# A change to a kernel

A Trainium2 kernel in Tile for eight cores. Each change is traced through the code before it is run; then its result is given, and at the end why.

## The inputs

From the reference program:

~~~python
D_MODEL = 1024
BATCH = 1
SEQ = 512
DEPTH = 2
D_MIX = D_MODEL
LRU_WIDTH = D_MIX // 2
LRU_BLOCKS = 8
LRU_BLOCK = LRU_WIDTH // LRU_BLOCKS
LRU_CONV = 4
LRU_C = 8.0
RET_HEADS = 4
RET_WIDTH = D_MIX // 4
RET_HEAD_DIM = RET_WIDTH // RET_HEADS
RET_CHUNK = 128
ROPE_BASE = 10000.0
HG_HEADS = 4
HG_WIDTH = D_MIX // 4
HG_HEAD_DIM = HG_WIDTH // HG_HEADS
HG_CHUNK = 64
IN_SPLITS = [LRU_WIDTH, LRU_WIDTH] + [RET_WIDTH] * 4 + [HG_WIDTH] * 4
IN_COLS = sum(IN_SPLITS)
D_FF = ((8 * D_MODEL // 3 + 255) // 256) * 256
FFN_CONV = 3
NORM_EPS = 1e-6
kernel_name = "hymba_style_rglru_retention_hgrn2_convffn"
_drawn_inputs = setup_float32
def setup_float32(seed: int = 0) -> dict:
    key = jax.random.key(0)
    ks = jax.random.split(key, 24)
    f32 = jnp.float32
    nrm = lambda k, shape, s: jax.random.normal(k, shape, f32) * s
    u = jax.random.uniform(ks[9], (DEPTH, LRU_WIDTH), f32, 0.9, 0.999)
    a0 = u ** (1.0 / LRU_C)
    lam = jnp.log(a0) - jnp.log1p(-a0)
    return {
        "x": nrm(ks[0], (BATCH, SEQ, D_MODEL), 1.0),
        "norm1_w": 1.0 + nrm(ks[1], (DEPTH, D_MODEL), 0.02),
        "w_in": nrm(ks[2], (DEPTH, D_MODEL, IN_COLS), D_MODEL ** -0.5),
        "lru_conv_w": nrm(ks[3], (DEPTH, LRU_CONV, LRU_WIDTH), LRU_CONV ** -0.5),
        "lru_conv_b": nrm(ks[4], (DEPTH, LRU_WIDTH), 0.01),
        "lru_wa": nrm(ks[5], (DEPTH, LRU_BLOCKS, LRU_BLOCK, LRU_BLOCK), LRU_BLOCK ** -0.5),
        "lru_ba": nrm(ks[6], (DEPTH, LRU_WIDTH), 0.01),
        "lru_wx": nrm(ks[7], (DEPTH, LRU_BLOCKS, LRU_BLOCK, LRU_BLOCK), LRU_BLOCK ** -0.5),
        "lru_bx": nrm(ks[8], (DEPTH, LRU_WIDTH), 0.01),
        "lru_lambda": lam,
        "ret_norm_w": 1.0 + nrm(ks[10], (DEPTH, RET_WIDTH), 0.02),
        "hg_lower_bounds": nrm(ks[11], (DEPTH, HG_WIDTH), 0.5),
        "hg_norm_w": 1.0 + nrm(ks[12], (DEPTH, HG_WIDTH), 0.02),
        "w_out": nrm(ks[13], (DEPTH, D_MIX, D_MODEL), D_MIX ** -0.5),
        "norm2_w": 1.0 + nrm(ks[14], (DEPTH, D_MODEL), 0.02),
        "ffn_w_up": nrm(ks[15], (DEPTH, D_MODEL, 2 * D_FF), D_MODEL ** -0.5),
        "ffn_conv_w": nrm(ks[16], (DEPTH, FFN_CONV, 2 * D_FF), FFN_CONV ** -0.5),
        "ffn_conv_b": nrm(ks[17], (DEPTH, 2 * D_FF), 0.01),
        "ffn_w_down": nrm(ks[18], (DEPTH, D_FF, D_MODEL), D_FF ** -0.5),
        "final_norm_w": 1.0 + nrm(ks[19], (D_MODEL,), 0.02),
    }
def setup_float32(seed=0):
    import zlib
    import numpy as np
    out = dict(_drawn_inputs(seed))
    spreads = {}
    factors = {'lru_ba': 64.0,
     'lru_bx': 64.0,
     'ret_norm_w': 6.514,
     'hg_lower_bounds': 2.922,
     'hg_norm_w': 6.799,
     'norm2_w': 2.776,
     'ffn_conv_b': 5.553,
     'final_norm_w': 8.037,
     'lru_conv_b': 4.355}
    for name, (base, spread) in spreads.items():
        noise = np.random.default_rng([zlib.crc32(name.encode()), seed]).standard_normal(out[name].shape)
        drawn = base * np.exp(spread * noise) if base else spread * noise
        out[name] = __import__('jax').numpy.asarray(drawn.astype(out[name].dtype))
    for name, factor in factors.items():
        out[name] = (out[name] * factor).astype(out[name].dtype)
    return out
def setup_inputs():
    return {k: jnp.asarray(v).astype(jnp.bfloat16) for k, v in setup_float32(0).items()}
~~~

## The kernel

This version passes the check below. Parts that the changes do not touch are left out, as marked.

~~~python
import numpy as np
import ml_dtypes
import concourse.bass as bass
from concourse import mybir
BF = mybir.dt.bfloat16
F32 = mybir.dt.float32
U16 = mybir.dt.uint16
A = mybir.AluOpType
AF = mybir.ActivationFunctionType
X = mybir.AxisListType.X
S = 512
HS = 256
D = 1024
DFF = 2816
FC = DFF // 8
FT = [(0, 128), (128, 128), (256, 96)]
EPS = 1e-6
GROUPS = [list(range(8))]
LEVELS = [1, 2, 4, 8, 16, 32]
GELU_C = 0.7978845608028654
EXPECT = 1500
MANUAL = {mybir.EngineType.PE, mybir.EngineType.Activation, mybir.EngineType.DVE, mybir.EngineType.Pool}
def input_shard_spec():
    eight = ("core_a", "core_b", "hbm")
    return {
        "w_out": (None, None, eight),
        "ffn_w_down": (None, eight, None),
    }
def _bf(a):
    return np.ascontiguousarray(a.astype(ml_dtypes.bfloat16))
def _rope_tables():
    inv = 10000.0 ** (-np.arange(0, 64, 2, dtype=np.float64) / 64)
    ang = np.arange(S, dtype=np.float64)[None, :] * inv[:, None]
    cos, sin = np.cos(ang), np.sin(ang)
    base = np.concatenate([cos, cos, -sin, sin], axis=0)
    out = np.zeros((4, 128, 2, S), np.float64)
    t = np.arange(S, dtype=np.float64)
    for h in range(4):
        lg = np.log1p(-(2.0 ** (-5.0 - h)))
        out[h, :, 0] = base * np.exp(t * lg)
        out[h, :, 1] = base * np.exp(-t * lg) * (64.0 ** -0.5)
    return _bf(out.reshape(4 * 128, 2 * S))
def _level_masks():
    m = np.arange(128)[:, None]
    n = np.arange(64)[None, :]
    out = np.zeros((128, len(LEVELS), 64), np.uint16)
    for i, s in enumerate(LEVELS):
        out[:, i] = ((m // (2 * s)) == (n // s)) & ((m % (2 * s)) < s)
    return out.reshape(128, -1)
def _consts():
    eye = np.eye(128)
    tri = np.triu(np.ones((128, 128)))
    stk = np.concatenate([np.eye(64), np.eye(64)], 0)
    return _bf(np.concatenate([eye, tri, np.ones((128, 128)), tri, stk], axis=1))
def kernel(tc, ins, outs):
    nc = tc.nc
    out = outs[0]
    PE, DVE, ACT, POOL, SP = nc.tensor, nc.vector, nc.scalar, nc.gpsimd, nc.sync
    c_cst = nc.inline_tensor(_consts(), name="c_cst")
    c_msk = nc.inline_tensor(_level_masks(), name="c_msk")
    c_rope = nc.inline_tensor(_rope_tables(), name="c_rope")
    with tc.sbuf_pool(name="const", bufs=1) as cp, tc.sbuf_pool(name="recv", bufs=1) as rp:
        spid = SP.partition_id()
        apid = POOL.partition_id()
        pid = nc.partition_id()
        o64 = (spid % 4) * 64
        o128 = (spid % 4) * 128
        own = spid * 128
        hbase = spid * 64 + 1024 + (spid // 4) * 768
        fg = spid * FC
        xr = cp.tile([128, 4, D], BF, name="xr")
        def load_x(i):
            SP.dma_start(out=xr[:, i, :], in_=ins["x"][0, i * 128:(i + 1) * 128, :])
        load_x(0)
        load_x(1)
        cst = cp.tile([128, 576], BF, name="cst")
        ACT.dma_start(out=cst[:], in_=c_cst[:])
        ident, pmask, ones, stk = cst[:, 0:128], cst[:, 128:512], cst[:, 256:384], cst[:, 512:576]
        ao64 = (apid % 4) * 64
        ao128 = (apid % 4) * 128
        aown = apid * 128
        nrow = cp.tile([8, 128], BF, name="nrow")
        ACT.dma_start(out=nrow[:], in_=ins["norm1_w"][0].rearrange("(k p) -> k p", p=128))
        prow = cp.tile([25, 128], BF, name="prow")
        POOL.memset(prow[:], 0.0)
        aid = ACT.partition_id()
        cid128 = (aid % 4) * 128
        ACT.dma_start(out=prow[0:8, :], in_=ins["lru_conv_w"][:, :, bass.ds(cid128, 128)].rearrange("l k c -> (l k) c"))
        wA, wL, wo1, wo2, wu, wd = [], [], [], [], [], []
        for l in range(2):
            wA.append(cp.tile([128, 8, 4, 64], BF, name=f"wA{l}"))
            wL.append(cp.tile([128, 8, 2, 128], BF, name=f"wL{l}"))
            wo1.append(cp.tile([128, 4, 128], BF, name=f"wo1{l}"))
            wo2.append(cp.tile([128, 4, 128], BF, name=f"wo2{l}"))
            wu.append(cp.tile([128, 8, 2, FC], BF, name=f"wu{l}"))
            wd.append(cp.tile([128, 3, D], BF, name=f"wd{l}"))
        frow = cp.tile([16, FC], BF, name="frow")
        xown = cp.tile([128, 4, 128], BF, name="xown")
        pc = cp.tile([128, 25], F32, name="pc")
        pn = cp.tile([128, 8], F32, name="pn")
        fp = cp.tile([128, 3, 16], F32, name="fp")
        mhalf = cp.tile([128, 4], F32, name="mhalf")
        POOL.memset(mhalf[:], -0.5)
        R = {}
        for h in range(2):
            R["y1", h] = rp.tile([128, 8, HS], BF, name=f"y1a{h}")
            R["y2", h] = rp.tile([128, 12, HS], BF, name=f"y2a{h}")
            R["m", h] = rp.tile([128, 8, 260], BF, name=f"rm{h}")
            R["d", h] = rp.tile([128, 8, HS], BF, name=f"rd{h}")
            R["n", h] = rp.tile([128, 8, 260], BF, name=f"rn{h}")
        def program(arm, cc, wp, pm, pl_, pf_, px):
            keys = [(a, l, h) for l in range(2) for a in ("y1", "y2", "m", "d", "x") for h in range(2)]
            sems = dict(zip(keys, cc.sems))
            def psm(name="psm"):
                return pm.tile([128, 512], F32, name=name, tag="m")
            def psf(name="psf"):
                return pf_.tile([128, 512], F32, name=name, tag="f")
            def psx(name="psx"):
                return px.tile([128, 512], F32, name=name, tag="x")
            def w(shape, dt, name, bufs=1, tag=None):
                return wp.tile(shape, dt, name=name, tag=tag or name, bufs=bufs)
            def load_lru(l):
                for j in range(2):
                    SP.dma_start(out=wL[l][:, :, j, :], in_=ins["w_in"][l][:, bass.ds(o128 + j * 512, 128)].rearrange("(k p) c -> p k c", p=128))
            def load_head(l, order):
                for j in order:
                    SP.dma_start(out=wA[l][:, :, j, :], in_=ins["w_in"][l][:, bass.ds(hbase + j * 256, 64)].rearrange("(k p) c -> p k c", p=128))
            def load_out(l):
                wo = ins["w_out"][l]
                SP.dma_start(out=wo1[l][:], in_=wo[0:512, :].rearrange("(k p) c -> p k c", p=128))
                SP.dma_start(out=wo2[l][0:64], in_=wo[512:768, :].rearrange("(k p) c -> p k c", p=64))
                SP.dma_start(out=wo2[l][64:128], in_=wo[768:1024, :].rearrange("(k p) c -> p k c", p=64))
            def load_ffn(l):
                u = ins["ffn_w_up"][l]
                for k0 in range(0, 8, 4):
                    for j in range(2):
                        SP.dma_start(out=wu[l][:, k0:k0 + 4, j, :],
                                     in_=u[k0 * 128:(k0 + 4) * 128, bass.ds(fg + j * DFF, FC)].rearrange("(k p) c -> p k c", p=128))
                d = ins["ffn_w_down"][l]
                for i, (r0, rn) in enumerate(FT):
                    SP.dma_start(out=wd[l][0:rn, i, :], in_=d[r0:r0 + rn, :])
            if arm == 0:
                load_lru(0)
                load_head(0, (0, 1))
# ... lines 145 to 148 left out
                POOL.memset(wbd[:], 0.0)
                for j, nm in enumerate(("lru_wa", "lru_wx")):
                    for b in range(2):
                        SP.dma_start(out=wbd[b * 64:(b + 1) * 64, :, j, b * 64:(b + 1) * 64],
                                     in_=ins[nm][:, bass.ds((spid % 4) * 2 + b, 1), :, :].rearrange("l o i j -> i (l o) j"))
                rope = w([128, 2, S], BF, "rope")
                SP.dma_start(out=rope[:], in_=c_rope[bass.ds(o128, 128), :].rearrange("p (a t) -> p a t", a=2))
            else:
                load_head(0, (1, 0, 2, 3))
                load_x(2)
                load_x(3)
                msk = w([128, len(LEVELS), 64], U16, "msk")
                SP.dma_start(out=msk[:], in_=c_msk[:].rearrange("p (a t) -> p a t", a=len(LEVELS)))
            load_out(0)
            SP.dma_start(out=xown[:], in_=ins["x"][0, :, bass.ds(own, 128)].rearrange("(i p) c -> p i c", p=128))
            for j in range(2):
                SP.dma_start(out=frow[j * 6:j * 6 + 6, :], in_=ins["ffn_conv_w"][:, :, bass.ds(fg + j * DFF, FC)].rearrange("l k c -> (l k) c"))
                SP.dma_start(out=frow[12 + j * 2:14 + j * 2, :], in_=ins["ffn_conv_b"][:, bass.ds(fg + j * DFF, FC)])
            load_ffn(0)
            def transposed_bf(tile):
                return tile[:].bitcast(BF)
            pt = psm("ppn")
            PE.transpose(transposed_bf(pt)[:, 0:8], nrow[:], ident[0:8, 0:8])
            DVE.tensor_copy(pn[:], transposed_bf(pt)[:, 0:8])
            if arm == 0:
                for r, nm in ((8, "lru_conv_b"), (10, "lru_ba"), (12, "lru_bx"), (14, "lru_lambda")):
                    POOL.dma_start(out=prow[r:r + 2, :], in_=ins[nm][:, bass.ds(ao128, 128)])
                POOL.dma_start(out=prow[23:25, 0:64], in_=ins["ret_norm_w"][:, bass.ds(ao64, 64)])
            else:
                for hh in range(2):
                    POOL.dma_start(out=prow[21:23, hh * 64:(hh + 1) * 64], in_=ins["hg_lower_bounds"][:, bass.ds(ao64, 64)])
                POOL.dma_start(out=prow[23:25, 64:128], in_=ins["hg_norm_w"][:, bass.ds(ao64, 64)])
            def chan_params():
                for r, nm in ((16, "norm1_w"), (18, "norm2_w")):
                    POOL.dma_start(out=prow[r:r + 2, :], in_=ins[nm][:, bass.ds(aown, 128)])
                POOL.dma_start(out=prow[20:21, :], in_=ins["final_norm_w"][bass.ds(aown, 128)].rearrange("(o c) -> o c", o=1))
                pt = psm("ppc")
                PE.transpose(transposed_bf(pt)[:, 0:25], prow[:], ident[0:25, 0:25])
                DVE.tensor_copy(pc[:], transposed_bf(pt)[:, 0:25])
            def ffn_params():
                for i, (r0, rn) in enumerate(FT):
                    pt = psx("pfp")
                    PE.transpose(transposed_bf(pt)[0:rn, 0:16], frow[:, r0:r0 + rn], ident[0:16, 0:16])
                    DVE.tensor_copy(fp[0:rn, i, :], transposed_bf(pt)[0:rn, 0:16])
                    if arm == 0:
                        DVE.tensor_scalar(fp[0:rn, i, 6:12], fp[0:rn, i, 6:12], 0.5, None, A.mult)
                        DVE.tensor_scalar(fp[0:rn, i, 14:16], fp[0:rn, i, 14:16], 0.5, None, A.mult)
            nwh = w([128, 2], F32, "nwh")
            if arm == 0:
                tiny = w([128, 1], F32, "tiny")
                POOL.memset(tiny[:], 1e-30)
# ... lines 200 to 203 left out
            else:
                fA = w([128, 2], F32, "fA")
                fB = w([128, 2], F32, "fB")
                kB = w([128, 2], F32, "kB")
                nkB = w([128, 2], F32, "nkB")
                hd = w([128, 1], F32, "hd")
                POOL.memset(fA[:], 0.5)
                POOL.memset(fB[:], 0.5)
                xks = []
                for h in range(2):
                    xks.append([w([128, 128], BF, f"xk{h}{i}") for i in range(7)])
            def consts():
                DVE.tensor_scalar(nwh[:], pc[:, 23:25], 0.5, None, A.mult)
                lam = pc[:, 14:16]
                if arm == 0:
                    DVE.tensor_scalar(hb[:], pc[:, 10:14], 0.5, None, A.mult)
                    DVE.tensor_scalar(t_a[:], lam, -1.0, None, A.mult)
                    DVE.tensor_tensor(t_a[:], t_a[:], lam, A.max)
                    ACT.activation(t_y[:], t_a[:], AF.Exp, scale=-1.0)
                    yield
                    DVE.tensor_scalar(t_u[:], t_y[:], 1.0, None, A.add)
                    ACT.activation(t_b[:], t_u[:], AF.Ln)
                    DVE.tensor_scalar(t_u[:], t_u[:], -1.0, None, A.add)
                    DVE.tensor_scalar(t_e[:], t_u[:], 0.0, None, A.is_equal)
                    DVE.tensor_scalar(t_u[:], t_u[:], 2.0 ** -24, None, A.max)
                    DVE.reciprocal(t_u[:], t_u[:])
                    DVE.tensor_scalar(t_a[:], lam, -1.0, 0.0, A.mult, A.max)
                    yield
                    DVE.tensor_tensor(t_b[:], t_b[:], t_u[:], A.mult)
                    DVE.tensor_tensor(t_b[:], t_b[:], t_e[:], A.add)
                    DVE.tensor_tensor(t_b[:], t_b[:], t_y[:], A.mult)
                    DVE.tensor_tensor(t_b[:], t_b[:], t_a[:], A.add)
                    DVE.tensor_scalar(chalf[:], t_b[:], -4.0, None, A.mult)
                    DVE.tensor_scalar(nchalf[:], t_b[:], 4.0, None, A.mult)
                else:
                    DVE.tensor_tensor(hd[:], pc[:, 22:23], pc[:, 21:22], A.subtract)
                    ACT.activation(hd[:], hd[:], AF.Tanh, scale=0.5)
                    DVE.tensor_scalar(fA[:, 1:2], hd[:], 0.25, 0.75, A.mult, A.add)
                    DVE.tensor_scalar(fB[:, 1:2], hd[:], -0.25, 0.25, A.mult, A.add)
                    DVE.tensor_scalar(kB[:], fB[:], 0.5, None, A.mult)
                    DVE.tensor_scalar(nkB[:], fB[:], -0.5, None, A.mult)
                    for h in range(2):
                        for t in xks[h]:
                            POOL.memset(t[:], 0.0)
                yield
            hm = {}
            hf = {}
            xres = {}
            xm = {}
            vv = {}
            qk = {}
            hprev = {}
            wq2 = {}
            for l in range(2):
                if arm == 0:
                    wq2[l] = w([128, 8, 2, 128], BF, f"wq2{l}")
            def prep_head(l):
                if arm == 0:
                    for j in range(2):
                        POOL.tensor_copy(wq2[l][:, :, j, 0:64], wA[l][:, :, j, :])
                        POOL.tensor_copy(wq2[l][:, :, j, 64:96], wA[l][:, :, j, 32:64])
                        POOL.tensor_copy(wq2[l][:, :, j, 96:128], wA[l][:, :, j, 0:32])
            def new_h(key, h):
                t = w([128, 8, 260 if h else HS], BF, f"h{key}{h}")
                return t
            def body(t, h):
                return t[:, :, 4:260] if h else t[:, :, :]
            def halo(cur, prev):
                POOL.tensor_copy(cur[:, :, 0:4], prev[:, :, 252:256])
            def rsqrt_rows(dst, ssq, inv_n, n):
                POOL.tensor_scalar(dst, ssq, inv_n, EPS, A.mult, A.add)
                POOL.tensor_tensor(dst, dst, mhalf[:, 0:n], A.pow)
            def norm0(h):
                ss = w([128, 2], F32, "ss0", 2)
                jk = w([128, D], BF, "junk0", 2, "ot")
                jk2 = w([128, D], BF, "junk1", 2, "ot")
                ACT.activation(jk[:], xr[:, 2 * h, :], AF.Square, accum_out=ss[:, 0:1])
                DVE.scalar_tensor_tensor(jk2[:], xr[:, 2 * h + 1, :], 1.0, xr[:, 2 * h + 1, :], A.mult, A.mult, accum_out=ss[:, 1:2])
                rs = w([128, 2], F32, "rs0", 2)
                rsqrt_rows(rs[:], ss[:], 1.0 / D, 2)
                dg = w([128, 2, 128], BF, "dg0", 2)
                for i in range(2):
                    DVE.tensor_scalar(dg[:, i, :], ident, rs[:, i:i + 1], None, A.mult)
                t = new_h("m", h)
                hm[0, h] = t
                b = body(t, h)
                yield
                for k in range(0, 8, 2):
                    pt = psf("pt0")
                    for kk in range(2):
                        for i in range(2):
                            PE.matmul(pt[:, kk * 256 + i * 128:kk * 256 + (i + 1) * 128], xr[:, 2 * h + i, (k + kk) * 128:(k + kk + 1) * 128], dg[:, i, :], start=True, stop=True)
                    ACT.activation(b[:, k, :], pt[:, 0:256], AF.Copy, scale=pn[:, k:k + 1])
                    DVE.tensor_scalar(b[:, k + 1, :], pt[:, 256:512], pn[:, k + 1:k + 2], None, A.mult)
                    if k == 6 and h:
                        halo(t, hm[0, 0])
                    yield
            def res0(h):
                pt = psx("ptr")
                ptb = transposed_bf(pt)
                for i in range(2):
                    PE.transpose(ptb[:, i * 128:(i + 1) * 128], xown[:, 2 * h + i, :], ident)
                xres[0, h] = w([128, HS], F32, f"xres{h}")
                DVE.tensor_copy(xres[0, h][:], ptb[:, 0:256])
            def weigh(x, wcol, h):
                snd = w([128, 260], BF, "snd", 2)
                o = 0 if h else 4
                sq = w([128, HS], BF, "sq", 2)
                ACT.activation(sq[:], x[:], AF.Square)
                DVE.tensor_scalar(snd[:, o:o + 256], x[:], wcol, None, A.mult)
                return snd, sq
            def row_sums(snd, sq, h):
                so = 256 if h else 0
                pq = psx("pq")
                for i in range(2):
                    PE.matmul(pq[:, i:i + 1], sq[:, i * 128:(i + 1) * 128], ones[:, 0:1], start=True, stop=True)
                DVE.tensor_copy(snd[:, so:so + 4].bitcast(F32), pq[:, 0:2])
            def gather(src, dst, key):
                inc = cc.remote_dma_broadcast_einops(dst, src, remote_sem=sems[key], repeat="R p f -> S p R f")
                cc.wait_inc(sems[key], inc, acquire=[dst], expected_ns=EXPECT)
            def row_scale(rcv, h):
                so = 256 if h else 0
                ssq = w([128, 2], F32, "ssq", 2)
                DVE.tensor_reduce(ssq[:], rcv[:, :, so:so + 4].bitcast(F32).rearrange("p r i -> p i r"), X, A.add)
                rs = w([128, 2], F32, "rs", 2)
                rsqrt_rows(rs[:], ssq[:], 1.0 / D, 2)
                return rs
            def norm_x(rcv, h, store, key, idx, prev, after=None):
# ... lines 332 to 335 left out
                for i in range(2):
                    DVE.tensor_scalar(dg[:, i, :], ident, rs[:, i:i + 1], None, A.mult)
                pr = psx("pr")
                PE.matmul(pr[:, 0:256], ones, dg[:].rearrange("p i c -> p (i c)"), start=True, stop=True)
                rsb = w([128, HS], BF, "rsb", 2)
# ... lines 341 to 345 left out
                def part(eng, k0, n):
                    eng.tensor_tensor(b[:, k0:k0 + n, :], rcv[:, k0:k0 + n, o:o + 256], rsb[:].unsqueeze(1).to_broadcast([128, n, HS]), A.mult)
# ... lines 348 to 357 left out
            def send_y(l, h, y1, y2):
                s1, s2 = sems["y1", l, h], sems["y2", l, h]
                dst1 = R["y1", h]
                if arm == 0:
                    cc.remote_dma_broadcast_einops(dst1[:], y1[:], remote_sem=s1, repeat="R p f -> S p R f")
                dst2 = R["y2", h]
                r = slice(arm * 64, arm * 64 + 64)
                slot = 0 if arm else 4
                inc = cc.remote_dma_broadcast_einops(dst2[r, slot:slot + 8, :], y2[r, :], remote_sem=s2, repeat="R p f -> S p R f")
                cc.wait_inc(s2, inc, acquire=[dst2[:, 4:8, :]], expected_ns=EXPECT)
                cc.wait_inc(s1, 8, acquire=[dst1[:, 0:4, :]])
            def vg(l, h):
                b = body(hm[l, h], h)
                if h == 0:
                    vv[l] = w([128, 4, 64], BF, "v", 2)
                pvg = psm("pvg")
                for i in range(2):
                    for k in range(8):
# ... lines 376 to 378 left out
                tg = w([128, 2, 64], F32, "tg", 2)
                ACT.activation(tg[:], g[:, :, 1, :], AF.Tanh, scale=0.5)
                sg = w([128, 2, 64], F32, "sg", 2)
                DVE.scalar_tensor_tensor(sg[:], tg[:], 1.0, g[:, :, 1, :], A.add, A.mult)
                return sg
            def head_norm(pov):
                oss = w([128, 2], F32, "oss", 2)
                osq = w([128, 2, 64], F32, "osq", 2)
                for i in range(2):
                    ACT.activation(osq[:, i, :], pov[:, i * 64:(i + 1) * 64], AF.Square, accum_out=oss[:, i:i + 1])
                ors = w([128, 2], F32, "ors", 2)
                rsqrt_rows(ors[:], oss[:], 1.0 / 64, 2)
                return ors
            def head_out(l, pov, sg, ors):
                yb = w([128, 2, 64], BF, "yb", 2)
                py = psm("py")
                pyb = transposed_bf(py)
                r = slice(arm * 64, arm * 64 + 64)
                for i in range(2):
                    DVE.scalar_tensor_tensor(yb[:, i, :], pov[:, i * 64:(i + 1) * 64], ors[:, i:i + 1], sg[:, i, :], A.mult, A.mult)
                    PE.transpose(pyb[r, i * 128:(i + 1) * 128], yb[:, i, :], ident)
                y2 = w([128, HS], BF, "y2", 2)
                DVE.tensor_scalar(y2[r, :], pyb[r, 0:256], nwh[r, l:l + 1], None, A.mult)
                return y2
            def mix_lru_ret(l, h):
# ... lines 404 to 407 left out
                o = 3 if h else 0
                plx = psm("plx")
                for k in range(8):
                    PE.matmul(plx[:, 0:n], wL[l][:, k, 0, :], t[:, k, lo:lo + n], start=(k == 0), stop=(k == 7))
                xc = w([128, HS], F32, "xc", 2)
                cw = pc[:, l * 4:l * 4 + 4]
                ACT.activation(xc[:], plx[:, o:o + 256], AF.Identity, scale=cw[:, 3:4], bias=pc[:, 8 + l:9 + l])
                xcb = w([128, HS], BF, "xcb", 2)
                for j in (1, 2, 3):
# ... lines 417 to 422 left out
                if h == 0:
                    qk[l] = w([64, 2, S], BF, "qk", 2)
                pq = psm("pqk")
                for j in range(2):
                    for k in range(8):
# ... lines 428 to 430 left out
                yield
                plg = psm("plg")
                for k in range(8):
                    PE.matmul(plg[:, 0:256], wL[l][:, k, 1, :], b[:, k, :], start=(k == 0), stop=(k == 7))
# ... lines 435 to 440 left out
                yield
                pg = psm("pg")
                for j in range(2):
                    PE.matmul(pg[:, j * 256:(j + 1) * 256], wbd[:, l, j, :], xcb[:], start=True, stop=True)
# ... lines 445 to 459 left out
                ACT.copy(qk[l][:, :, h * 256:(h + 1) * 256], pr[0:64, :].rearrange("p (j n) -> p j n", j=2))
                ACT.activation(g2[:], g2[:], AF.Tanh, scale=GELU_C)
                yield
                sg = vg(l, h)
# ... lines 464 to 468 left out
                n0 = h * 256
                pd = psm("pd")
                PE.matmul(pd[:, 0:256], kk[:, n0:n0 + 128], q[:, n0:n0 + 256], start=True, stop=True)
                PE.matmul(pd[:, 256:384], kk[:, n0 + 128:n0 + 256], q[:, n0 + 128:n0 + 256], start=True, stop=True)
                P = w([128, 384], BF, "P", 2)
                DVE.tensor_tensor(P[:], pd[:, 0:384], pmask, A.mult)
                if h:
                    po = psm("pof")
                    for j in range(2):
                        PE.matmul(po[:, j * 256:(j + 1) * 256], kk[:, j * 128:(j + 1) * 128], q[:, 256:512], start=True, stop=True)
# ... lines 479 to 485 left out
                yield
                pov = psm("pov")
                for i in range(2):
                    terms = [(P[:, 0:128], 2 * h)] if i == 0 else [(P[:, 128:256], 2 * h), (P[:, 256:384], 2 * h + 1)]
# ... lines 490 to 501 left out
            def mix_hgrn(l, h):
                b = body(hm[l, h], h)
                pf = psm("pf")
                def proj(dst, j):
                    for c in range(2):
                        for k in range(8):
                            PE.matmul(dst[c * 64:(c + 1) * 64, 0:128], wA[l][:, k, j, :], b[:, k, c * 128:(c + 1) * 128], start=(k == 0), stop=(k == 7))
                proj(pf, 1)
                th = w([128, 128], F32, "th", 2)
                ACT.activation(th[:], pf[:, 0:128], AF.Tanh, scale=0.5)
                G = w([128, 128], F32, "G", 2)
                DVE.tensor_scalar(G[:], th[:], fB[:, l:l + 1], fA[:, l:l + 1], A.mult, A.add)
                kk = w([128, 128], F32, "kk", 2)
                DVE.tensor_scalar(kk[:], th[:], nkB[:, l:l + 1], kB[:, l:l + 1], A.mult, A.add)
                H = w([128, 128], F32, "H", 2)
# ... lines 517 to 519 left out
                yield
                pq = psm("pqh")
                proj(pq, 0)
                tq = w([128, 128], F32, "tq", 2)
                ACT.activation(tq[:], pq[:, 0:128], AF.Tanh, scale=0.5)
                q2 = w([128, 128], F32, "q2", 2)
                DVE.scalar_tensor_tensor(q2[:], tq[:], 1.0, pq[:, 0:128], A.add, A.mult)
# ... lines 527 to 530 left out
                P = w([128, 2, 128], BF, "Ph", 2)
                def two():
                    return pl_.tile([128, 2, 512], F32, name="pl", tag="pl")
                def evac(li, pl):
                    s = 1 << li
                    nb = 64 // s
                    if s <= 32:
                        DVE.copy_predicated(
                            P[:].rearrange("p g (b t s) -> p g b t s", t=2, s=s)[:, :, :, 1, :],
                            msk[:, li, :].rearrange("p (b s) -> p b s", s=s).unsqueeze(1).to_broadcast([128, 2, nb, s]),
                            pl[:, :, 0:64].rearrange("p g (b s) -> p g b s", s=s))
                    else:
                        ACT.copy(P[0:64, :, 64:128], pl[0:64, :, 0:64])
                sg = None
                pend = None
                for li in range(-1, 7):
                    pl = two()
                    if li < 0:
                        sg = vg(l, h)
                        for c in range(2):
                            r = slice(c * 64, (c + 1) * 64)
                            PE.matmul(pl[:, c, 0:128], kb[r, :], qb[r, :], start=True, stop=True)
                        DVE.tensor_tensor(P[:], pl[:, :, 0:128], ident.unsqueeze(1).to_broadcast([128, 2, 128]), A.mult)
                        yield
                        continue
                    s = 1 << li
                    nb = 64 // s
                    def vw(t, half):
                        return t[:].rearrange("p (b t s) -> p b t s", t=2, s=s)[:, :, half, :]
# ... lines 560 to 583 left out
                for c in range(2):
                    if 2 * h + c > 0:
                        DVE.tensor_tensor(xqs[:, c, :], q2[c * 64:(c + 1) * 64, :], G[c * 64:(c + 1) * 64, :], A.mult)
                pk = psm("pkT")
                PE.transpose(transposed_bf(pk)[:, 0:128], kh[:], ident)
                kT = w([128, 128], BF, "kT", 2)
                ACT.copy(kT[:], transposed_bf(pk)[:, 0:128])
                yield
                pov = psm("pov")
                pkv = psm("pkv")
                for c in range(2):
                    t = 2 * h + c
# ... lines 596 to 611 left out
                yield
            def outp(l, h):
                pw = psx("pw")
                for r in range(4):
                    PE.matmul(pw[:, 0:256], wo1[l][:, r, :], R["y1", h][:, r, :], start=(r == 0), stop=False)
                for r in range(4):
                    PE.matmul(pw[:, 0:256], wo2[l][:, r, :], R["y2", h][:, 4 + r, :], start=False, stop=(r == 3))
                xm[h] = w([128, HS], F32, f"xm{h}")
                DVE.tensor_tensor(xm[h][:], pw[:, 0:256], xres[l, h][:], A.add)
                snd, sq = weigh(xm[h], pc[:, 18 + l:19 + l], h)
                yield
                row_sums(snd, sq, h)
                gather(snd[:].bitcast(F32), R["m", h][:].bitcast(F32), ("m", l, h))
                yield
            def ffn(l, h):
                t = hf[h]
                n = 258 if h else 256
                lo = 2 if h else 0
                o = 2 if h else 0
                aT = w([128, 3, HS], BF, "aT", 2)
                for i, (r0, rn) in enumerate(FT):
                    cv = []
                    for j in range(2):
# ... lines 635 to 637 left out
                        t0 = w([128, HS], F32, f"t0{j}", 3)
                        tap = fp[0:rn, i, j * 6 + l * 3:j * 6 + l * 3 + 3]
                        ACT.activation(t0[0:rn, :], pu[0:rn, o:o + 256], AF.Identity, scale=tap[:, 2:3], bias=fp[0:rn, i, 12 + j * 2 + l:13 + j * 2 + l])
                        for m in (1, 2):
                            d0 = 0 if h else m
                            DVE.scalar_tensor_tensor(t0[0:rn, d0:256], pu[0:rn, o + d0 - m:o + 256 - m], tap[:, 2 - m:3 - m], t0[0:rn, d0:256], A.mult, A.add)
                        cv.append(t0)
                        if j == 0:
                            g0 = w([128, HS], F32, "g0", 2)
                            yield
                    if arm == 0:
                        ACT.activation(g0[0:rn, :], cv[0][0:rn, :], AF.Tanh, scale=0.5)
                        DVE.scalar_tensor_tensor(g0[0:rn, :], g0[0:rn, :], 1.0, cv[0][0:rn, :], A.add, A.mult)
                    else:
# ... lines 652 to 669 left out
            def residual(l, h):
                ps = psx("psu")
                for r in range(8):
                    PE.matmul(ps[:, 0:256], ident, R["d", h][:, r, :], start=(r == 0), stop=(r == 7))
                t = w([128, HS], F32, f"xres{h}")
                DVE.tensor_tensor(t[:], ps[:, 0:256], xm[h][:], A.add)
                xres[l + 1, h] = t
            def send1(h):
                residual(0, h)
                snd, sq = weigh(xres[1, h], pc[:, 17:18], h)
                yield
                row_sums(snd, sq, h)
                gather(snd[:].bitcast(F32), R["n", h][:].bitcast(F32), ("x", 0, h))
                yield
            def fin_send(h):
                residual(1, h)
                snd, sq = weigh(xres[2, h], pc[:, 20:21], h)
                yield
                o, so = (0, 256) if h else (4, 0)
                row_sums(snd, sq, h)
                st = w([128, 260], BF, "sndT", 2)
                pt = psx("ptf")
                ptb = transposed_bf(pt)
                for i in range(2):
                    PE.transpose(ptb[:, i * 128:(i + 1) * 128], snd[:, o + i * 128:o + (i + 1) * 128], ident)
                ACT.copy(st[:, o:o + 256], ptb[:, 0:256])
                DVE.tensor_copy(st[:, so:so + 4].bitcast(F32), snd[:, so:so + 4].bitcast(F32))
                gather(st[:].bitcast(F32), R["n", h][:].bitcast(F32), ("x", 1, h))
                yield
            def fin_out(h):
                rcv = R["n", h]
                o = 0 if h else 4
                rs = row_scale(rcv, h)
                yield
                for i in range(2):
                    ot = w([128, 8, 128], BF, "ot", 2, "ot")
                    src = rcv[:, :, o + i * 128:o + (i + 1) * 128]
                    if i and h:
                        ACT.activation(ot[:], src, AF.Copy, scale=rs[:, i:i + 1])
                    else:
                        DVE.tensor_scalar(ot[:], src, rs[:, i:i + 1], None, A.mult)
                    r0 = (2 * h + i) * 128
                    SP.dma_start(out=out[0, r0:r0 + 128, :], in_=ot[:].rearrange("p r c -> p (r c)"))
                yield
            def load1a():
                t = hf[1]
                if arm == 0:
                    POOL.tensor_copy(wL[1][0:1, 0, :, 0:1], t[0:1, 0:2, 0:1])
                    load_lru(1)
                POOL.tensor_copy(wA[1][0:1, 0, :, 0:1], t[0:1, 0:4, 0:1])
                load_head(1, (0, 1, 2, 3))
                load_out(1)
            def load1b():
                t = hm[1, 0]
                POOL.tensor_copy(wu[1][0:1, :, :, 0:1], t[0:1, :, 0:2].rearrange("p k (a o) -> p k a o", o=1))
                POOL.tensor_copy(wd[1][0:1, :, 0:1], t[0:1, 0:3, 0:1])
                load_ffn(1)
            def once(*fns):
                for f in fns:
                    f()
                yield
            mix = mix_hgrn if arm else mix_lru_ret
            stages = {
                "nA": lambda: norm0(0), "nB": lambda: norm0(1),
                "cp": lambda: once(chan_params), "k": consts,
                "ph0": lambda: once(lambda: prep_head(0)), "ph1": lambda: once(lambda: prep_head(1)),
                "fp": lambda: once(ffn_params, lambda: res0(0), lambda: res0(1)),
                "A": lambda: mix(0, 0), "B": lambda: mix(0, 1), "C": lambda: mix(1, 0), "D": lambda: mix(1, 1),
                "oA": lambda: outp(0, 0), "oB": lambda: outp(0, 1), "oC": lambda: outp(1, 0), "oD": lambda: outp(1, 1),
                "pA": lambda: norm_x(R["m", 0], 0, hf, "f", 0, None), "pB": lambda: norm_x(R["m", 1], 1, hf, "f", 1, 0, load1a),
                "pC": lambda: norm_x(R["m", 0], 0, hf, "f", 0, None), "pD": lambda: norm_x(R["m", 1], 1, hf, "f", 1, 0),
                "qA": lambda: norm_x(R["n", 0], 0, hm, "m", (1, 0), None, load1b), "qB": lambda: norm_x(R["n", 1], 1, hm, "m", (1, 1), (1, 0)),
                "FA": lambda: ffn(0, 0), "FB": lambda: ffn(0, 1), "FC": lambda: ffn(1, 0), "FD": lambda: ffn(1, 1),
                "sA": lambda: send1(0), "sB": lambda: send1(1),
                "eA": lambda: fin_send(0), "eB": lambda: fin_send(1), "zA": lambda: fin_out(0), "zB": lambda: fin_out(1),
            }
            head = ["""nA nA cp nA nA nA ph0 A k k A k nB A nB nB A nB nB A A A B A B A fp
                       B B B B oA B oA B pA B pA pA""",
                    """nA nA cp nA nA nA ph0 k A A nB A nB A nB A nB A nB A A A A A B A B A fp
                       B B B B B oA B B oA B B B pA B pA pA"""][arm]
            mid = """FA FA FA oB FA oB FA FA FA pB FA pB FA FA pB ph1
                     FB FB FB sA FB sA FB FB FB qA FB qA FB qA FB"""
            turn = ["""C C C sB C C sB C C C C qB qB qB
                       D D oC D D oC D D pC D pC D pC FC D""",
                    """C C C C sB C C sB C C C C C C C qB qB qB
                       D D D D oC D D oC D D pC D pC D D D pC FC D"""][arm]
            last = """FC FC FC oD FC oD FC FC pD FC pD FC FC pD
                      FD FD FD eA FD eA FD FD FD zA FD zA FD FD eB eB zB zB"""
            live = {}
            with tc.manual_schedule(engines=MANUAL):
                for name in " ".join((head, mid, turn, last)).split():
                    if name not in live:
                        live[name] = stages[name]()
                    next(live[name])
            left = {k: sum(1 for _ in g) for k, g in live.items()}
            assert not any(left.values()), left
        with tc.collective(replica_groups=GROUPS, shared_outs=[t[:] for t in R.values()], sems=20) as cc:
            with tc.If(pid < 4) as cmp:
                with tc.sbuf_pool(name="w0", bufs=1) as wp, tc.psum_pool(name="m0", bufs=3) as pm, tc.psum_pool(name="f0", bufs=3) as pf_, tc.psum_pool(name="x0", bufs=2) as px:
                    program(0, cc, wp, pm, None, pf_, px)
            with cmp.Else():
                with tc.sbuf_pool(name="w1", bufs=1) as wp, tc.psum_pool(name="m1", bufs=2) as pm, tc.psum_pool(name="l1", bufs=1) as pl_, tc.psum_pool(name="f1", bufs=2) as pf_, tc.psum_pool(name="x1", bufs=2) as px:
                    program(1, cc, wp, pm, pl_, pf_, px)
~~~

## The check

Each version is built for the chip and then run in the instruction-level simulator with its race detector on. The run must end, and the outputs must be finite and agree with the reference within bounds. A version can fail by a data race, a semaphore race, a deadlock, NaN or inf, wrong values, a read of memory that it has not written, or a refusal by the build. The simulator fills memory that was never written with NaN and refuses most reads of bytes that still belong to an earlier tile. Tile gives a tile its slot at its first write; tiles of one tag take their slots in the order in which the code first writes them, while other ready work may be reordered; a deadlock over slots is found when the kernel is built. The race detector takes semaphore waits and drains, with what follows from them, as order. Queue order serves between TensorE's matmuls and transposes, except in the row-tile case below; on another engine it does not order a compute instruction's write after an earlier compute instruction's read, whatever the distance. It also counts as data races, when nothing orders them, two engines on one PSUM bank and 32-partition quadrant, reads included; two matmuls from different row tiles of one tiling mode into one bank and quadrant; and two Pool instructions in which different Q7 cores both read or both write the same 16 partitions, the cores being counted from each operand's start partition. A wait on an engine's compute instruction covers its earlier compute instructions. Most reads of SBUF or PSUM bytes last written under another tensor's name are refused, padding included.

## Change 1, to the kernel above

~~~diff
--- before.py
+++ after.py
@@ -19,7 +19,7 @@
 LEVELS = [1, 2, 4, 8, 16, 32]
 GELU_C = 0.7978845608028654
 EXPECT = 1500
-MANUAL = {mybir.EngineType.PE, mybir.EngineType.Activation, mybir.EngineType.DVE, mybir.EngineType.Pool}
+MANUAL = {mybir.EngineType.PE, mybir.EngineType.Activation, mybir.EngineType.DVE}
 def input_shard_spec():
     eight = ("core_a", "core_b", "hbm")
     return {
@@ -73,19 +73,26 @@
             SP.dma_start(out=xr[:, i, :], in_=ins["x"][0, i * 128:(i + 1) * 128, :])
         load_x(0)
         load_x(1)
+        warm = cp.tile([128, 1], F32, name="warm")
+        DVE.memset(warm[:], 0.0)
+        ACT.activation(warm[:], warm[:], AF.Tanh)
         cst = cp.tile([128, 576], BF, name="cst")
-        ACT.dma_start(out=cst[:], in_=c_cst[:])
+        SP.dma_start(out=cst[:], in_=c_cst[:])
         ident, pmask, ones, stk = cst[:, 0:128], cst[:, 128:512], cst[:, 256:384], cst[:, 512:576]
         ao64 = (apid % 4) * 64
         ao128 = (apid % 4) * 128
         aown = apid * 128
         nrow = cp.tile([8, 128], BF, name="nrow")
         ACT.dma_start(out=nrow[:], in_=ins["norm1_w"][0].rearrange("(k p) -> k p", p=128))
-        prow = cp.tile([25, 128], BF, name="prow")
-        POOL.memset(prow[:], 0.0)
-        aid = ACT.partition_id()
-        cid128 = (aid % 4) * 128
-        ACT.dma_start(out=prow[0:8, :], in_=ins["lru_conv_w"][:, :, bass.ds(cid128, 128)].rearrange("l k c -> (l k) c"))
+        prow = cp.tile([20, 128], BF, name="prow")
+        POOL.dma_start(out=prow[0:8, :], in_=ins["lru_conv_w"][:, :, bass.ds(ao128, 128)].rearrange("l k c -> (l k) c"))
+        for r, nm in ((8, "lru_conv_b"), (10, "lru_ba"), (12, "lru_bx"), (14, "lru_lambda")):
+            POOL.dma_start(out=prow[r:r + 2, :], in_=ins[nm][:, bass.ds(ao128, 128)])
+        for hh in range(2):
+            POOL.dma_start(out=prow[16:18, hh * 64:(hh + 1) * 64], in_=ins["hg_lower_bounds"][:, bass.ds(ao64, 64)])
+        POOL.dma_start(out=prow[18:20, 0:64], in_=ins["ret_norm_w"][:, bass.ds(ao64, 64)])
+        POOL.dma_start(out=prow[18:20, 64:128], in_=ins["hg_norm_w"][:, bass.ds(ao64, 64)])
+        orow = cp.tile([5, 128], BF, name="orow")
         wA, wL, wo1, wo2, wu, wd = [], [], [], [], [], []
         for l in range(2):
             wA.append(cp.tile([128, 8, 4, 64], BF, name=f"wA{l}"))
@@ -96,7 +103,8 @@
             wd.append(cp.tile([128, 3, D], BF, name=f"wd{l}"))
         frow = cp.tile([16, FC], BF, name="frow")
         xown = cp.tile([128, 4, 128], BF, name="xown")
-        pc = cp.tile([128, 25], F32, name="pc")
+        pc = cp.tile([128, 20], F32, name="pc")
+        po_ = cp.tile([128, 5], F32, name="po_")
         pn = cp.tile([128, 8], F32, name="pn")
         fp = cp.tile([128, 3, 16], F32, name="fp")
         mhalf = cp.tile([128, 4], F32, name="mhalf")
@@ -167,24 +175,14 @@
             load_ffn(0)
             def transposed_bf(tile):
                 return tile[:].bitcast(BF)
-            pt = psm("ppn")
-            PE.transpose(transposed_bf(pt)[:, 0:8], nrow[:], ident[0:8, 0:8])
-            DVE.tensor_copy(pn[:], transposed_bf(pt)[:, 0:8])
-            if arm == 0:
-                for r, nm in ((8, "lru_conv_b"), (10, "lru_ba"), (12, "lru_bx"), (14, "lru_lambda")):
-                    POOL.dma_start(out=prow[r:r + 2, :], in_=ins[nm][:, bass.ds(ao128, 128)])
-                POOL.dma_start(out=prow[23:25, 0:64], in_=ins["ret_norm_w"][:, bass.ds(ao64, 64)])
-            else:
-                for hh in range(2):
-                    POOL.dma_start(out=prow[21:23, hh * 64:(hh + 1) * 64], in_=ins["hg_lower_bounds"][:, bass.ds(ao64, 64)])
-                POOL.dma_start(out=prow[23:25, 64:128], in_=ins["hg_norm_w"][:, bass.ds(ao64, 64)])
-            def chan_params():
-                for r, nm in ((16, "norm1_w"), (18, "norm2_w")):
-                    POOL.dma_start(out=prow[r:r + 2, :], in_=ins[nm][:, bass.ds(aown, 128)])
-                POOL.dma_start(out=prow[20:21, :], in_=ins["final_norm_w"][bass.ds(aown, 128)].rearrange("(o c) -> o c", o=1))
-                pt = psm("ppc")
-                PE.transpose(transposed_bf(pt)[:, 0:25], prow[:], ident[0:25, 0:25])
-                DVE.tensor_copy(pc[:], transposed_bf(pt)[:, 0:25])
+            def own_rows():
+                for r, nm in ((0, "norm1_w"), (2, "norm2_w")):
+                    POOL.dma_start(out=orow[r:r + 2, :], in_=ins[nm][:, bass.ds(aown, 128)])
+                POOL.dma_start(out=orow[4:5, :], in_=ins["final_norm_w"][bass.ds(aown, 128)].rearrange("(o c) -> o c", o=1))
+            def to_columns(rows, cols, n):
+                pt = psx("ppc")
+                PE.transpose(transposed_bf(pt)[:, 0:n], rows[:], ident[0:n, 0:n])
+                DVE.tensor_copy(cols[:], transposed_bf(pt)[:, 0:n])
             def ffn_params():
                 for i, (r0, rn) in enumerate(FT):
                     pt = psx("pfp")
@@ -213,7 +211,7 @@
                 for h in range(2):
                     xks.append([w([128, 128], BF, f"xk{h}{i}") for i in range(7)])
             def consts():
-                DVE.tensor_scalar(nwh[:], pc[:, 23:25], 0.5, None, A.mult)
+                DVE.tensor_scalar(nwh[:], pc[:, 18:20], 0.5, None, A.mult)
                 lam = pc[:, 14:16]
                 if arm == 0:
                     DVE.tensor_scalar(hb[:], pc[:, 10:14], 0.5, None, A.mult)
@@ -236,7 +234,7 @@
                     DVE.tensor_scalar(chalf[:], t_b[:], -4.0, None, A.mult)
                     DVE.tensor_scalar(nchalf[:], t_b[:], 4.0, None, A.mult)
                 else:
-                    DVE.tensor_tensor(hd[:], pc[:, 22:23], pc[:, 21:22], A.subtract)
+                    DVE.tensor_tensor(hd[:], pc[:, 17:18], pc[:, 16:17], A.subtract)
                     ACT.activation(hd[:], hd[:], AF.Tanh, scale=0.5)
                     DVE.tensor_scalar(fA[:, 1:2], hd[:], 0.25, 0.75, A.mult, A.add)
                     DVE.tensor_scalar(fB[:, 1:2], hd[:], -0.25, 0.25, A.mult, A.add)
@@ -278,9 +276,13 @@
                 jk = w([128, D], BF, "junk0", 2, "ot")
                 jk2 = w([128, D], BF, "junk1", 2, "ot")
                 ACT.activation(jk[:], xr[:, 2 * h, :], AF.Square, accum_out=ss[:, 0:1])
-                DVE.scalar_tensor_tensor(jk2[:], xr[:, 2 * h + 1, :], 1.0, xr[:, 2 * h + 1, :], A.mult, A.mult, accum_out=ss[:, 1:2])
+                if h:
+                    ACT.activation(jk2[:], xr[:, 3, :], AF.Square, accum_out=ss[:, 1:2])
+                else:
+                    DVE.scalar_tensor_tensor(jk2[:], xr[:, 1, :], 1.0, xr[:, 1, :], A.mult, A.mult, accum_out=ss[:, 1:2])
                 rs = w([128, 2], F32, "rs0", 2)
                 rsqrt_rows(rs[:], ss[:], 1.0 / D, 2)
+                yield
                 dg = w([128, 2, 128], BF, "dg0", 2)
                 for i in range(2):
                     DVE.tensor_scalar(dg[:, i, :], ident, rs[:, i:i + 1], None, A.mult)
@@ -618,7 +620,7 @@
                     PE.matmul(pw[:, 0:256], wo2[l][:, r, :], R["y2", h][:, 4 + r, :], start=False, stop=(r == 3))
                 xm[h] = w([128, HS], F32, f"xm{h}")
                 DVE.tensor_tensor(xm[h][:], pw[:, 0:256], xres[l, h][:], A.add)
-                snd, sq = weigh(xm[h], pc[:, 18 + l:19 + l], h)
+                snd, sq = weigh(xm[h], po_[:, 2 + l:3 + l], h)
                 yield
                 row_sums(snd, sq, h)
                 gather(snd[:].bitcast(F32), R["m", h][:].bitcast(F32), ("m", l, h))
@@ -676,14 +678,14 @@
                 xres[l + 1, h] = t
             def send1(h):
                 residual(0, h)
-                snd, sq = weigh(xres[1, h], pc[:, 17:18], h)
+                snd, sq = weigh(xres[1, h], po_[:, 1:2], h)
                 yield
                 row_sums(snd, sq, h)
                 gather(snd[:].bitcast(F32), R["n", h][:].bitcast(F32), ("x", 0, h))
                 yield
             def fin_send(h):
                 residual(1, h)
-                snd, sq = weigh(xres[2, h], pc[:, 20:21], h)
+                snd, sq = weigh(xres[2, h], po_[:, 4:5], h)
                 yield
                 o, so = (0, 256) if h else (4, 0)
                 row_sums(snd, sq, h)
@@ -731,7 +733,8 @@
             mix = mix_hgrn if arm else mix_lru_ret
             stages = {
                 "nA": lambda: norm0(0), "nB": lambda: norm0(1),
-                "cp": lambda: once(chan_params), "k": consts,
+                "n1": lambda: once(lambda: to_columns(nrow, pn, 8)), "cp": lambda: once(lambda: to_columns(prow, pc, 20)),
+                "or": lambda: once(own_rows), "oc": lambda: once(lambda: to_columns(orow, po_, 5)), "k": consts,
                 "ph0": lambda: once(lambda: prep_head(0)), "ph1": lambda: once(lambda: prep_head(1)),
                 "fp": lambda: once(ffn_params, lambda: res0(0), lambda: res0(1)),
                 "A": lambda: mix(0, 0), "B": lambda: mix(0, 1), "C": lambda: mix(1, 0), "D": lambda: mix(1, 1),
@@ -743,10 +746,10 @@
                 "sA": lambda: send1(0), "sB": lambda: send1(1),
                 "eA": lambda: fin_send(0), "eB": lambda: fin_send(1), "zA": lambda: fin_out(0), "zB": lambda: fin_out(1),
             }
-            head = ["""nA nA cp nA nA nA ph0 A k k A k nB A nB nB A nB nB A A A B A B A fp
-                       B B B B oA B oA B pA B pA pA""",
-                    """nA nA cp nA nA nA ph0 k A A nB A nB A nB A nB A nB A A A A A B A B A fp
-                       B B B B B oA B B oA B B B pA B pA pA"""][arm]
+            head = ["""nA n1 nA or cp nA nA nA nA ph0 k nB A k nB A k A A nB nB A A nB nB A B A A
+                       B fp B B oA B B oA oc B B pA B pA pA""",
+                    """nA n1 nA or cp nA nA nA nA ph0 k A nB A nB A nB A nB A nB A nB A A A A A B A B A fp
+                       B B B B B oA B B oc oA B B B pA B pA pA"""][arm]
             mid = """FA FA FA oB FA oB FA FA FA pB FA pB FA FA pB ph1
                      FB FB FB sA FB sA FB FB FB qA FB qA FB qA FB"""
             turn = ["""C C C sB C C sB C C C C qB qB qB
@@ -760,7 +763,7 @@
                 for name in " ".join((head, mid, turn, last)).split():
                     if name not in live:
                         live[name] = stages[name]()
-                    next(live[name])
+                    assert next(live[name], 1) is None, name
             left = {k: sum(1 for _ in g) for k, g in live.items()}
             assert not any(left.values()), left
         with tc.collective(replica_groups=GROUPS, shared_outs=[t[:] for t in R.values()], sems=20) as cc:
~~~

### Trace

1. Hunks in order.
 - `MANUAL` loses `mybir.EngineType.Pool`.
 - A new [128,1] F32 tile `warm` gets a DVE memset and an in-place ACT Tanh. `cst` now loads from SP.
 - `prow` shrinks from 25 to 20 rows, loses its memset and is filled by Pool DMAs for both arms. A new tile `orow` [5,128] is declared.
 - `pc` shrinks to 20 columns, and a new tile `po_` [128,5] F32 is declared.
 - `chan_params` and the `ppn` block go. `own_rows` and `to_columns` (tag "x" of `px`) come in.
 - `consts` reads `pc[:, 18:20]`, `17:18` and `16:17`.
 - `norm0` squares chunk 3 on ACT for h=1 and gains a yield.
 - `outp`, `send1` and `fin_send` read `po_` in place of `pc`.
 - Stages `n1`, `or` and `oc` are added, both head strings are rewritten, and the driver asserts on each `next`.

2. `warm`: `DVE.memset(warm[:], 0.0)` writes all 128 elements before `ACT.activation(warm[:], warm[:], AF.Tanh)` reads them. Tile supplies the semaphore between the two engines. The ACT operation overwrites the element it reads, in place, and nothing reads it later. Closed.

3. `prow` without its memset: are all 20 rows and all 128 columns written? Rows 0:8 come from `lru_conv_w` (2 layers × 4 taps). Rows 8, 10, 12 and 14 start two rows each, covering 8:16. Rows 16:18 are filled in the two 64-column halves by the `hh` loop. Rows 18:20 get columns 0:64 from `ret_norm_w` and 64:128 from `hg_norm_w`. Together that is 20 × 128 with no hole, and the transpose reads `rows[:]` with `ident[0:20, 0:20]`. The DMAs stand before the arms in the code, so Tile gives the transpose a dependency on each. Complete.

4. Column meanings in `pc`: conv weights 0:8, conv bias 8:10, gates 10:14, lambda 14:16, hgrn bounds 16:18, head norms 18:20. `hd` takes layer 1 minus layer 0, `pc[:, 17:18]` and `pc[:, 16:17]`, matching the old 22 and 21. `nwh` takes 18:20; arm 0 uses partitions 0:64 (`ret_norm_w`) and arm 1 uses 64:128 (`hg_norm_w`), the slice `r` in `head_out`. `ao128` and `ao64` use `apid % 4`, the same offsets as before. These indices agree.

5. Columns in `po_`: `orow` rows 0:2 are norm1, 2:4 norm2 and 4 the final norm. `outp` reads `2 + l`, `send1` reads column 1 (norm1, layer 1), and `fin_send` reads column 4. Values are right provided they are written first. The transposes have an odd count of 5: the Trainium skill's PSUM page says a 2-byte transpose with an odd count zeroes the half-word after the last element. The copy reads only 0:5, so that half-word is never used.

6. Yield counts under the new assertion. `norm0` yields after `rsqrt_rows`, after `body`, and at k=0, 2, 4, 6: six in all. Arm 0 names nA 1+1+4 = 6 times and nB 1+1+2+2 = 6. Arm 1 also names nA six times; its nB entries number 6. `consts` yields 3 times in arm 0 and once in arm 1; the heads name `k` three times and once. Arm 0's A: 1+1+2+2+1+2 = 9, equal to the nine C entries of the unchanged `turn`. Its B: 1+1+2+2+2+1 = 9. `oA` appears twice for two yields, `pA` three times as `pC` does. `or`, `oc`, `n1` and `cp` appear once each, one yield each. No assertion trips here.

7. Early order: `n1` stands after the first nA and before the third nA entry, where `scale=pn[:, k:k + 1]` is first read. `cp` precedes `k` and the first A. So `pn` and `pc` have writers first. `or` issues the three DMAs into `orow` before `oc` in both arms.

8. Is `po_` written before its first reader? Its only writer is `DVE.tensor_copy(cols[:], ...)` inside `to_columns(orow, po_, 5)`, stage `oc`. Arm 0's head ends `B fp B B oA B B oA oc B B pA B pA pA`. The first resume of `oA` runs `outp(0, 0)` from its top: eight matmuls into `pw`, the add into `xm[0]`, then `weigh(xm[h], po_[:, 2 + l:3 + l], h)`, and only afterwards the first `yield`. `weigh` issues `DVE.tensor_scalar(snd[:, o:o + 256], x[:], wcol, None, A.mult)`, which reads `po_[:, 2:3]` on 128 partitions. At that point `oc` has not run; it comes after the second `oA`. A generator emits its instructions when resumed, so the read is recorded ahead of every write.

9. Does anything move the copy forward? Both the `tensor_scalar` and the `tensor_copy` are DVE instructions, and DVE stays in `MANUAL`, so the given order holds. Tile would in any case record the pair as write-after-read, not as a dependency of the reader on the copy. No memset of `po_` exists. In arm 1, `B B B B B oA B B oc oA` also places the first `oA` ahead of `oc`. That arm's cores run only the Else branch, so arm 0's copy does not supply their bytes. The read of unwritten `po_` is certain on all eight cores.

10. How does it surface? Never-written SBUF is NaN in the simulator, and the check lists a read of memory not written as its own failure. If the simulator did not stop there, NaN would enter `snd`, be broadcast into `R["m", 0]` and reach the outputs. A builder refusal is possible too, since the tile has no slot in arm 0 before its first write.

11. Remaining places. `norm0` for h=1 writes `ss[:, 1:2]` from ACT, and `rsqrt_rows` waits on both accumulators through Tile. Taking Pool out of `MANUAL` lets ready Pool work move, but Tile's tracked dependencies still order its data. `to_columns` uses one of the two "x" slots and frees it after its copy. `mix_lru_ret`, `mix_hgrn`, `ffn` and `norm_x` are partly left out; nothing here rests on them.

12. Weighing: the one certain fault is the first `oA` reading `po_[:, 2:3]` before `oc` writes it, on every schedule and in both arms. Every other place closed. The forecast is a failure as a read of never-written memory, with NaN or a build refusal as less likely labels for the same fault.

Verdict before the run: it reads memory that it has not written, or goes out of bounds (chance of passing: 4 in 100).

### Result

The version read memory that it had not written, or went out of bounds.

~~~text
concourse.bass_interp.WorkerFailure: Worker process crashed during simulation: 1 (exit code 1), 2 (exit code 1), 3 (exit code 1), 4 (exit code 1), 5 (exit code 1), 6 (exit code 1), 7 (exit code 1), 8 (exit code 1)
Worker 1 raised RuntimeError: Attempt to read data for sbuf tensor po__147 (id: 27) accessed memory that's uninitialized
(The other workers' errors are in this exception's `raised`, and on stderr.)
~~~

## Trying a fix

Step 8 found this fault: `po__147` in Worker 1's message is the tile `po_`, whose columns 2:3 the first `oA` reads before `oc` fills them, also in arm 1 by step 9. A repair must put `oc` ahead of that `oA` in both heads.

~~~diff
--- before.py
+++ after.py
@@ -748,7 +748,7 @@
             }
             head = ["""nA n1 nA or cp nA nA nA nA ph0 k nB A k nB A k A A nB nB A A nB nB A B A A
-                       B fp B B oA B B oA oc B B pA B pA pA""",
+                       B fp B B oc oA B B oA B B pA B pA pA""",
                     """nA n1 nA or cp nA nA nA nA ph0 k A nB A nB A nB A nB A nB A nB A A A A A B A B A fp
-                       B B B B B oA B B oc oA B B B pA B pA pA"""][arm]
+                       B B B B B oc oA B B oA B B B pA B pA pA"""][arm]
             mid = """FA FA FA oB FA oB FA FA FA pB FA pB FA FA pB ph1
                      FB FB FB sA FB sA FB FB FB qA FB qA FB qA FB"""
~~~

With `oc` before `oA`, all five columns of `po_` are written before any `weigh` reads them, and `or` already precedes `oc`. Entry counts stay the same. The tile `ppc` takes one of the two "x" slots and its copy precedes `pw`, so no slot deadlock is expected. The remaining risk is a second fault hidden by the early stop, most likely from Pool work now outside `MANUAL`; a pass is clearly more likely. Chance of passing: 87 in 100.

The patched version passed the check.

The run confirms that with `oc` ahead of the first `oA` in both heads the version passes; it was not run on a chip. This cures the fault and keeps every part of the change. It gives up only the later place of `oc`: its transpose and copy now stand before `outp(0, 0)`. Neither head was tested alone. Another place between `or` and that `oA` would give the same order to the read.

## Why change 1 failed

The check refuses most reads of SBUF bytes that nothing has written, this `DVE.tensor_scalar`'s read of `po_` among them. A generator's instructions are recorded when it is resumed, and DVE keeps the hand-written order, so a later write cannot serve an earlier read.

In the kernel before the change, `pc` held these weights and `cp` was the third entry of both heads, before any `oA`.

A chip would be harmed too (not run): the code would scale the first half's layer 0 send by whatever bytes SBUF held there.

The trace in hindsight. The forecast of the failure was right, and by the real cause. Steps 8 and 9 decided it, and both hold. The recounts agree: six yields in `norm0`, nine A and nine B entries in arm 0, three `k` entries in arm 0 and one in arm 1.

Step 10 left open a build refusal or NaN; the message settles that the program was built and the simulator stopped at the read. It prints the error of worker 1 alone, so the same cause on the other seven is likely, as both heads have the order. The patched version changed only the place of `oc` and passed, so no second fault of the change was hidden behind this one in that run.

To carry over. When a tile is split and its new half is filled by its own stage in a hand-written order, find in each arm the entry whose resume first reads it, counting the generator's `yield`s up to that read, and check that the entry that writes those bytes stands before it.
